# Decoder trunk: gated convolutions, latent attention, paged sample attention, feed-forward

A Trainium2 kernel in raw Bass, and a series of changes to it. Each change is traced through the code, then its result is given.

The kernel carries 1024 prompt tokens and 32 sample tokens through stages that keep activations in SBUF with the channels on the partitions, split into `GROUPS` = 3 column groups of `GW` tokens. Each stage gives each engine that it uses its own queue: DMA queues load weights or cache runs, the tensor queue multiplies into PSUM banks, the scalar and vector queues empty those banks, and gpsimd handles padding, states and gathers. Within a stage, order between instructions on different engines that share a buffer comes from counting semaphores, with each wait naming the number of increments it needs. Most outer loops run through `peeled`, which traces the first pass with Python integers and the rest as a `Fori` loop whose wait counts are computed from the loop register. Buffers such as `slot`, `bank`, `squares` and `work` are reused from pass to pass, so each rewrite has to wait for the last reader.

## The inputs

The reference program's inputs, by name, type and shape:

~~~text
x_prompt: float32 [1, 1024, 1024]
x_sample: float32 [8, 4, 1024]
state_conv_a: float32 [1, 8, 30, 512]
state_conv_b: float32 [1, 8, 2, 512]
cache_kv_latent: float32 [1, 320, 128, 256]
cache_k_rope: float32 [1, 320, 128, 64]
page_table: int32 [8, 32]
mix_pre_gain: float32 [2, 1024]
mix_post_gain: float32 [2, 1024]
ffn_pre_gain: float32 [2, 1024]
ffn_post_gain: float32 [2, 1024]
w_ffn_gate: float32 [2, 1024, 2816]
w_ffn_up: float32 [2, 1024, 2816]
w_ffn_down: float32 [2, 2816, 1024]
w_in_conv: float32 [1, 1024, 2560]
conv_a_w: float32 [1, 31, 512]
conv_a_b: float32 [1, 512]
ln_a_gain: float32 [1, 512]
ln_a_bias: float32 [1, 512]
conv_b_w: float32 [1, 3, 512]
w_out_conv: float32 [1, 1024, 1024]
w_in_mla: float32 [1, 1024, 704]
q_norm_gain: float32 [1, 384]
w_uq: float32 [1, 384, 1536]
kv_norm_gain: float32 [1, 256]
w_uk: float32 [1, 256, 8, 128]
w_uv: float32 [1, 256, 8, 128]
w_o_mla: float32 [1, 1024, 1024]
~~~

## The kernel

This version passes the check below. Parts that the changes do not touch are left out, as marked.

~~~python
from contextlib import ExitStack
import numpy as np
import concourse.bass as bass
from concourse import mybir
F32 = mybir.dt.float32
I32 = mybir.dt.int32
U32 = mybir.dt.uint32
ALU = mybir.AluOpType
ACT = mybir.ActivationFunctionType
AX_X = mybir.AxisListType.X
P = 128
SEQ, DEC_BATCH, DEC_SEQ = 1024, 8, 4
SAMPLE = DEC_BATCH * DEC_SEQ
TOKENS = SEQ + SAMPLE
GROUPS = 3
GW = TOKENS // GROUPS
D = 1024
DC = D // P
D_FF = 2816
FC = D_FF // P
CHAN = 512
CC = CHAN // P
TAPS_A, TAPS_B = 31, 3
PAD_A, PAD_B = TAPS_A - 1, TAPS_B - 1
HEADS = 8
Q_LORA, KV_LORA, ROPE, NOPE, VDIM = 384, 256, 64, 128, 128
QC, LC = Q_LORA // P, KV_LORA // P
QT = SEQ // P
PAGE, PAGES = 128, 32
RUN = 32
RUNS_PER_PAGE = PAGE // RUN
SM_SCALE = float((NOPE + ROPE) ** -0.5)
RMS_EPS, LN_EPS = 1e-6, 1e-5
NEG = -1e30
ROW_MIX_PRE, ROW_MIX_POST, ROW_FFN_PRE, ROW_FFN_POST = 0, 16, 32, 48
ROW_CONV_B = 64
ROW_BIAS_A = ROW_CONV_B + TAPS_B * CC
ROW_LN_G = ROW_BIAS_A + CC
ROW_LN_B = ROW_LN_G + CC
ROW_QN = ROW_LN_B + CC
ROW_KVN = ROW_QN + QC
PARAM_ROWS = ROW_KVN + LC
TAP_ROWS = TAPS_A * CC
def group(t):
    return slice(t * GW, (t + 1) * GW)
def peeled(eng, n, body):
    body(0, True)
    if n > 1:
        with eng.Fori(1, n) as i:
            body(i, False)
# ... lines 51 to 55 left out
def load_stage(nc, c, t):
    with ExitStack() as ctx:
        sb = lambda n, s, d=F32: ctx.enter_context(nc.sbuf_tensor(n, s, d))
        sem = lambda n: nc.alloc_semaphore(n)
# ... lines 60 to 65 left out
        bank = [ctx.enter_context(nc.psum_tensor(f"turn{j}", [P, 512], F32)) for j in range(4)]
# ... lines 67 to 84 left out
        SA = 4 * PAD_A
# ... lines 86 to 91 left out
        def _(sp):
            sp.dma_start(c.ident[:], t["ident"]).then_inc(consts_landed, 16)
            def step(i, first):
                for j in range(2):
                    if not first:
                        sp.wait_ge(turned, 4 * i - 2 + 2 * j)
                    sp.dma_start(rows[j][:], x[2 * i + j]).then_inc(landed[j], 16)
            peeled(sp, QT // 2, step)
# ... lines 100 to 116 left out
            def step(i, first):
                for j in range(2):
                    act.wait_ge(turned, 4 * i + 2 * j + 2)
                    act.copy(c.y[:, 4:8, bass.ts(2 * i + j, P)],
                             bank[2 * j + 1][:].rearrange("p (k n) -> p k n", k=4)).then_inc(kept, 1)
            peeled(act, QT // 2, step)
        @block.gpsimd
        def _(pool):
            pool.memset(c.ones[:], 1.0).then_inc(ones_set, 1)
        @block.vector
        def _(dve):
            def step(i, first):
                for j in range(2):
                    dve.wait_ge(turned, 4 * i + 2 * j + 1)
                    dve.tensor_copy(c.y[:, 0:4, bass.ts(2 * i + j, P)],
                                    bank[2 * j][:].rearrange("p (k n) -> p k n", k=4)).then_inc(small_kept, 1)
            peeled(dve, QT // 2, step)
            for n, (dst, b, w, v) in enumerate(small_out):
                dve.wait_ge(small_turned, n + 1)
                dve.tensor_copy(dst, v(bank[b])).then_inc(small_kept, 1)
        @block.tensor
        def _(pe):
            pe.wait_ge(consts_landed, 16)
            def step(i, first):
                for j in range(2):
                    pe.wait_ge(landed[j], 16 * i + 16)
                    for half in range(2):
                        if not first:
                            if half == 0:
                                pe.wait_ge(small_kept, 2 * i + j - 1)
                            else:
                                pe.wait_ge(kept, 2 * i + j - 1)
                        for k in range(4):
                            mm = pe.transpose(bank[2 * j + half][:, k * P:(k + 1) * P],
                                              rows[j][:, (4 * half + k) * P:(4 * half + k + 1) * P], c.ident[:])
                        mm.then_inc(turned, 1)
# ... lines 153 to 160 left out
def norm_stage(nc, c, tag, rounds):
    R = len(rounds)
    with ExitStack() as ctx:
        sb = lambda n, s, d=F32: ctx.enter_context(nc.sbuf_tensor(f"{n}_{tag}", s, d))
        sem = lambda n: nc.alloc_semaphore(f"{n}_{tag}")
# ... lines 166 to 170 left out
        total = ctx.enter_context(nc.psum_tensor(f"total_{tag}", [P, GW], F32))
        squared, summed = sem("squared"), sem("summed")
        mean_set, root_set, rstd_set = sem("mean_set"), sem("root_set"), sem("rstd_set")
        scaled, applied = sem("scaled"), sem("applied")
        n_scaled = sum(r[1] for r in rounds if r[4] is not None)
        block = ctx.enter_context(nc.Block())
        @block.scalar
        def _(act):
            def step(g, first):
                for j, (src, chunks, col, dst, res) in enumerate(rounds):
                    if j or not first:
                        act.wait_ge(summed, g * R + j)
                    if j:
                        act.wait_ge(applied, g * R + j)
                    act.activation(squares[:, 0:chunks, :], src[:, 0:chunks, bass.ts(g, GW)],
                                   ACT.Square).then_inc(squared, 1)
                    act.wait_ge(mean_set, g * R + j + 1)
                    act.activation(root[:], mean[:], ACT.Sqrt).then_inc(root_set, 1)
            peeled(act, GROUPS, step)
        @block.tensor
        def _(pe):
            def step(g, first):
                for j, (src, chunks, col, dst, res) in enumerate(rounds):
                    pe.wait_ge(squared, g * R + j + 1)
                    if j or not first:
                        pe.wait_ge(mean_set, g * R + j)
                    for k in range(chunks):
                        mm = pe.matmul(total[:], c.ones[:], squares[:, k, :], start=(k == 0), stop=(k == chunks - 1))
                    mm.then_inc(summed, 1)
            peeled(pe, GROUPS, step)
        @block.vector
        def _(dve):
            def step(g, first):
                n = 0
                for j, (src, chunks, col, dst, res) in enumerate(rounds):
                    now = bass.ts(g, GW)
                    dve.wait_ge(summed, g * R + j + 1)
                    if j or not first:
                        dve.wait_ge(root_set, g * R + j)
                    dve.tensor_scalar(mean[:], total[:], 1.0 / (chunks * P), RMS_EPS, ALU.mult, ALU.add).then_inc(mean_set, 1)
                    dve.wait_ge(root_set, g * R + j + 1)
                    dve.reciprocal(rstd[:], root[:]).then_inc(rstd_set, 1)
                    dve.wait_ge(rstd_set, g * R + j + 1)
                    for k in range(chunks):
                        ins = dve.scalar_tensor_tensor(out=(dst if res is None else src)[:, k, now], in0=src[:, k, now],
# ... lines 216 to 220 left out
                    if res is not None:
                        dve.wait_ge(scaled, g * n_scaled + n)
                        ins = dve.tensor_tensor(res[:, 0:chunks, now], res[:, 0:chunks, now], src[:, 0:chunks, now], ALU.add)
                    ins.then_inc(applied, 1)
                    if res is not None and j + 1 < R:
                        dve.wait_ge(applied, g * R + j + 1)
            peeled(dve, GROUPS, step)
def project_stage(nc, c, tag, w, k_chunks, widths, src, dst):
    pairs = sum(x == P for x in widths) // 2
    with ExitStack() as ctx:
        sem = lambda n: nc.alloc_semaphore(f"{n}_{tag}")
        slot = [ctx.enter_context(nc.sbuf_tensor(f"w{j}_{tag}", [P, k_chunks, P], F32)) for j in range(2)]
        bank = [[ctx.enter_context(nc.psum_tensor(f"out{j}{g}_{tag}", [P, GW], F32)) for g in range(GROUPS)] for j in range(2)]
# ... lines 234 to 240 left out
        def _(sp):
            def load(q, j, width, first):
                if not first:
                    sp.wait_ge(done[j], 3 * q)
                sp.dma_start(slot[j][:, :, 0:width], w_view[:, :, bass.ds((2 * q + j) * P, width)]).then_inc(landed[j], 16)
            def step(q, first):
                for j in range(2):
                    load(q, j, P, first)
            peeled(sp, pairs, step)
            for j, width in tail:
                load(pairs, j, width, False)
        @block.tensor
        def _(pe):
            def product(q, j, width, first):
                pe.wait_ge(landed[j], 16 * q + 16)
                for g in range(GROUPS):
                    if not first:
# ... lines 258 to 262 left out
            def step(q, first):
                for j in range(2):
                    product(q, j, P, first)
# ... lines 266 to 269 left out
        def _(act):
            def keep(q, j, width):
                for g in range(GROUPS):
                    act.wait_ge(done[j], 3 * q + g + 1)
                    act.copy(dst[0:width, 2 * q + j, group(g)], bank[j][g][0:width, :]).then_inc(kept[j], 1)
            def step(q, first):
                for j in range(2):
                    keep(q, j, P)
            peeled(act, pairs, step)
            for j, width in tail:
                keep(pairs, j, width)
def conv_stage(nc, c, t, mix):
    A_GATE, A_VAL, B_GATE, C_GATE, B_IN = range(5)
    column = {A_VAL: 0, A_GATE: 1, B_GATE: 2, C_GATE: 3, B_IN: 4}
    with ExitStack() as ctx:
        sb = lambda n, s, d=F32: ctx.enter_context(nc.sbuf_tensor(n, s, d))
        sem = lambda n: nc.alloc_semaphore(n)
        slot = [sb(f"w_in{s}", [P, DC, P]) for s in range(5)]
        sig, bg, cg, bi = (sb(n, [P, TOKENS]) for n in ("a_sigmoid", "b_gate", "c_gate", "b_in"))
        apad = sb("a_prompt", [P, PAD_A + SEQ])
        apad_s = sb("a_sample", [P, DEC_BATCH, PAD_A + DEC_SEQ])
        zpad = sb("z_prompt", [P, PAD_B + SEQ])
        zpad_s = sb("z_sample", [P, DEC_BATCH, PAD_B + DEC_SEQ])
        bank = [[ctx.enter_context(nc.psum_tensor(f"proj{j}{g}", [P, GW], F32)) for g in range(GROUPS)] for j in range(2)]
# ... lines 294 to 300 left out
        LAST = SEQ - (GROUPS - 1) * GW
        TA, TB_ = 2 * TAPS_A, 2 * TAPS_B
        @block.sync
        def _(sp):
            def step(i, first):
                for s in range(5):
                    if not first:
                        sp.wait_ge(done, 15 * i - 15 + 3 * s + 3)
                    sp.dma_start(slot[s][:], w_view[:, :, bass.ds(column[s] * CHAN + i * P, P)]).then_inc(landed[s], 16)
            for i in range(CC):
                step(i, i == 0)
        @block.tensor
        def _(pe):
            def step(i, first):
                for s in range(5):
                    pe.wait_ge(landed[s], 16 * i + 16)
                    for g in range(GROUPS):
                        if s == A_GATE and not first:
# ... lines 319 to 323 left out
                        if s == C_GATE:
                            pe.wait_ge(glu_done, 4 * i + (g + 1 if g < 2 else 4))
                        if s == B_IN:
                            pe.wait_ge(act_kept, 12 * i + 3 + g + 1)
# ... lines 328 to 333 left out
        def _(act):
            def step(i, first):
                for s, out, func in ((A_GATE, sig, ACT.Sigmoid), (B_GATE, bg, ACT.Copy), (C_GATE, cg, ACT.Copy), (B_IN, bi, ACT.Copy)):
                    for g in range(GROUPS):
                        act.wait_ge(done, 15 * i + 3 * s + g + 1)
                        if not first and g == 0:
                            if s == A_GATE:
                                act.wait_ge(glu_done, 4 * i)
                            elif s == B_GATE:
                                act.wait_ge(b_done, i)
                            else:
                                act.wait_ge(z_done, 4 * i)
                        act.activation(out[:, group(g)], bank[s % 2][g][:], func).then_inc(act_kept, 1)
            peeled(act, CC, step)
        @block.gpsimd
        def _(pool):
            pool.memset(apad[:, 0:PAD_A], 0.0).then_inc(pads_zero, 1)
            pool.memset(zpad[:, 0:PAD_B], 0.0).then_inc(pads_zero, 1)
            SA = DEC_BATCH * PAD_A
            def step(i, first):
                if not first:
                    pool.wait_ge(tails_kept, i)
                    pool.wait_ge(tap, TA * i)
                    pool.wait_ge(b_done, i)
                pool.tensor_copy(apad_s[:, :, 0:PAD_A],
                                 c.state[:, i, 0:SA].rearrange("p (b w) -> p b w", b=DEC_BATCH)).then_inc(state_set, 1)
                pool.tensor_copy(zpad_s[:, :, 0:PAD_B],
                                 c.state[:, i, SA:SA + DEC_BATCH * PAD_B].rearrange("p (b w) -> p b w", b=DEC_BATCH)
                                 ).then_inc(state_set, 1)
                pool.wait_ge(glu_done, 4 * i + 4)
                pool.wait_ge(state_set, 2 * i + 2)
                pool.tensor_copy(c.tails[:, i, 0:PAD_A], apad[:, SEQ:SEQ + PAD_A])
                pool.tensor_copy(c.tails[:, i, PAD_A:PAD_A + SA].rearrange("p (b w) -> p b w", b=DEC_BATCH),
                                 apad_s[:, :, DEC_SEQ:DEC_SEQ + PAD_A])
                pool.wait_ge(z_done, 4 * i + 4)
                o = PAD_A + SA
                pool.tensor_copy(c.tails[:, i, o:o + PAD_B], zpad[:, SEQ:SEQ + PAD_B])
                pool.tensor_copy(c.tails[:, i, o + PAD_B:o + PAD_B + DEC_BATCH * PAD_B].rearrange("p (b w) -> p b w", b=DEC_BATCH),
                                 zpad_s[:, :, DEC_SEQ:DEC_SEQ + PAD_B]).then_inc(tails_kept, 1)
            peeled(pool, CC, step)
        @block.vector
        def _(dve):
            def steps_view(x):
                return x.rearrange("p (b s) -> p b s", b=DEC_BATCH)
            def step(i, first):
                if first:
                    dve.wait_ge(pads_zero, 2)
                else:
                    dve.wait_ge(tails_kept, i)
                for g in range(GROUPS):
                    dve.wait_ge(done, 15 * i + 3 * A_VAL + g + 1)
# ... lines 385 to 411 left out
                for w in range(TAPS_B):
                    wcol = c.param[:, bass.ds(ROW_CONV_B + w * CC + i, 1)]
                    for part, (src, out) in enumerate(((zpad[:, w:w + SEQ], mix[:, CC + i, 0:SEQ]),
                                                       (zpad_s[:, :, w:w + DEC_SEQ], steps_view(mix[:, CC + i, SEQ:TOKENS])))):
                        if w == 0:
                            dve.tensor_scalar(out, src, wcol, None, ALU.mult).then_inc(tap_b, 1)
                        else:
                            dve.wait_ge(tap_b, TB_ * i + 2 * w + part - 1)
# ... lines 420 to 423 left out
            peeled(dve, CC, step)
def conv_norm_stage(nc, c, t, mix):
    SA = DEC_BATCH * PAD_A
    HALF = SA // 2
    with ExitStack() as ctx:
        sb = lambda n, s, d=F32: ctx.enter_context(nc.sbuf_tensor(n, s, d))
        sem = lambda n: nc.alloc_semaphore(n)
        squares = sb("ln_squares", [P, CC, GW])
        mean, var, root, rstd = (sb(n, [P, GW]) for n in ("ln_mean", "ln_var", "ln_root", "ln_rstd"))
        total, total2 = (ctx.enter_context(nc.psum_tensor(n, [P, GW], F32)) for n in ("ln_total", "ln_total2"))
        bank = [ctx.enter_context(nc.psum_tensor(f"state_out{j}", [P, 512], F32)) for j in range(5)]
        out_ap, out_bp = sb("new_a_prompt", [PAD_A, CHAN]), sb("new_b_prompt", [PAD_B, CHAN])
        out_as = sb("new_a_sample", [HALF, 2, CHAN])
# ... lines 437 to 443 left out
        @block.tensor
        def _(pe):
            for n, (at, width, out) in enumerate(pieces):
                for k in range(CC):
                    mm = pe.transpose(bank[n][0:width, k * P:(k + 1) * P], c.tails[:, k, at:at + width], c.ident[:])
                mm.then_inc(turned, 1)
            def step(g, first):
                if not first:
                    pe.wait_ge(mean_set, g)
                for k in range(CC):
                    mm = pe.matmul(total[:], c.ones[:], mix[:, k, bass.ts(g, GW)], start=(k == 0), stop=(k == CC - 1))
                mm.then_inc(summed, 1)
                pe.wait_ge(squared, g + 1)
                for k in range(CC):
                    mm = pe.matmul(total2[:], c.ones[:], squares[:, k, :], start=(k == 0), stop=(k == CC - 1))
                mm.then_inc(summed2, 1)
            peeled(pe, GROUPS, step)
        @block.scalar
        def _(act):
            def step(g, first):
                act.wait_ge(centred, 4 * g + 4)
                act.activation(squares[:], mix[:, 0:CC, bass.ts(g, GW)], ACT.Square).then_inc(squared, 1)
                act.wait_ge(var_set, g + 1)
                act.activation(root[:], var[:], ACT.Sqrt).then_inc(root_set, 1)
            peeled(act, GROUPS, step)
            def step(g, first):
                act.wait_ge(scaled, 4 * g + 4)
                for k in range(CC):
                    act.activation(mix[:, k, bass.ts(g, GW)], mix[:, k, bass.ts(g, GW)], ACT.Silu,
                                   bias=c.param[:, ROW_LN_B + k:ROW_LN_B + k + 1],
                                   scale=c.param[:, ROW_LN_G + k:ROW_LN_G + k + 1]).then_inc(silu_done, 1)
            peeled(act, GROUPS, step)
        @block.vector
        def _(dve):
            for n, (at, width, out) in enumerate(pieces):
                dve.wait_ge(turned, n + 1)
                dve.tensor_copy(out, bank[n][0:width, :]).then_inc(kept, 1)
            def step(g, first):
                now = bass.ts(g, GW)
                dve.wait_ge(summed, g + 1)
                dve.tensor_scalar(mean[:], total[:], 1.0 / CHAN, None, ALU.mult).then_inc(mean_set, 1)
                dve.wait_ge(mean_set, g + 1)
                for k in range(CC):
                    dve.tensor_tensor(mix[:, k, now], mix[:, k, now], mean[:], ALU.subtract).then_inc(centred, 1)
                dve.wait_ge(summed2, g + 1)
                dve.tensor_scalar(var[:], total2[:], 1.0 / CHAN, LN_EPS, ALU.mult, ALU.add).then_inc(var_set, 1)
                dve.wait_ge(root_set, g + 1)
                dve.reciprocal(rstd[:], root[:]).then_inc(rstd_set, 1)
                dve.wait_ge(rstd_set, g + 1)
                for k in range(CC):
                    dve.tensor_tensor(mix[:, k, now], mix[:, k, now], rstd[:], ALU.mult).then_inc(scaled, 1)
            peeled(dve, GROUPS, step)
        @block.sync
        def _(sp):
            sp.wait_ge(kept, len(pieces))
            sp.dma_start(t["new_conv_a_prompt"].rearrange("l b w c -> (l b w) c"), out_ap[:]).then_inc(stored, 16)
            a_s = t["new_conv_a_sample"].rearrange("l b w c -> (l b w) c")
            for j in range(2):
                sp.dma_start(a_s[j * HALF:(j + 1) * HALF, :], out_as[:, j, :]).then_inc(stored, 16)
            sp.dma_start(t["new_conv_b_prompt"].rearrange("l b w c -> (l b w) c"), out_bp[:]).then_inc(stored, 16)
            sp.dma_start(t["new_conv_b_sample"].rearrange("l b w c -> (l b w) c"), out_bs[:]).then_inc(stored, 16)
            sp.wait_ge(stored, 80)
def ffn_stage(nc, c, layer, t):
    NB = DC * GROUPS
    with ExitStack() as ctx:
        sb = lambda n, s, d=F32: ctx.enter_context(nc.sbuf_tensor(f"{n}{layer}", s, d))
        sem = lambda n: nc.alloc_semaphore(f"{n}{layer}")
        ps = lambda n, s: ctx.enter_context(nc.psum_tensor(f"{n}{layer}", s, F32))
        w_gate, w_up, w_down = sb("w_gate", [P, DC, P]), sb("w_up", [P, DC, P]), sb("w_down", [P, D])
        silu, hidden = sb("silu", [P, TOKENS]), sb("hidden", [P, TOKENS])
        gate_bank = [ps(f"gate_bank{g}_", [P, GW]) for g in range(GROUPS)]
        up_bank = [ps(f"up_bank{g}_", [P, GW]) for g in range(GROUPS)]
        down_bank = [ps(f"down_bank{j}_", [P, GW]) for j in range(2)]
# ... lines 517 to 525 left out
        def _(sp):
            def load_gate(f):
                sp.dma_start(w_gate[:], gate_view[:, :, bass.ds(f * P, P)]).then_inc(gate_landed, 16)
            def load_up(f):
                sp.dma_start(w_up[:], up_view[:, :, bass.ds(f * P, P)]).then_inc(up_landed, 16)
            load_gate(0)
            load_up(0)
            def step(f, first):
                sp.wait_ge(gate_done, 3 * f + 3)
                load_gate(f + 1)
                if not first:
                    sp.wait_ge(down_done, NB * f)
                sp.dma_start(w_down[:], down_view[f]).then_inc(down_landed, 16)
                sp.wait_ge(up_done, 3 * f + 3)
                load_up(f + 1)
# ... lines 541 to 544 left out
        def _(pe):
            def down(f):
                pe.wait_ge(down_landed, 16 * f + 16)
                for m in range(DC):
                    for g in range(GROUPS):
# ... lines 550 to 553 left out
                        pe.matmul(down_bank[n % 2][:], w_down[:, m * P:(m + 1) * P], hidden[:, group(g)],
                                  start=True, stop=True).then_inc(down_done, 1)
            def half(f, first, landed, weights, bank, used, done):
                pe.wait_ge(landed, 16 * f + 16)
                for g in range(GROUPS):
                    if not first:
# ... lines 560 to 563 left out
            def step(f, first):
                half(f, first, gate_landed, w_gate, gate_bank, silu_done, gate_done)
                if not first:
                    down(f - 1)
                half(f, first, up_landed, w_up, up_bank, hidden_set, up_done)
# ... lines 569 to 571 left out
        def _(act):
            def step(f, first):
                for g in range(GROUPS):
                    act.wait_ge(gate_done, 3 * f + g + 1)
                    if not first:
                        act.wait_ge(hidden_set, 3 * f - 2 + g)
                    act.activation(silu[:, group(g)], gate_bank[g][:], ACT.Silu).then_inc(silu_done, 1)
            peeled(act, FC, step)
# ... lines 580 to 593 left out
            def step(f, first):
                if not first:
                    add(f - 1)
                for g in range(GROUPS):
                    dve.wait_ge(up_done, 3 * f + g + 1)
                    dve.wait_ge(silu_done, 3 * f + g + 1)
                    dve.tensor_tensor(hidden[:, group(g)], up_bank[g][:], silu[:, group(g)], ALU.mult).then_inc(hidden_set, 1)
            peeled(dve, FC, step)
            add(FC - 1)
def latent_stage(nc, c, t, k):
    with ExitStack() as ctx:
        sb = lambda n, s, d=F32: ctx.enter_context(nc.sbuf_tensor(n, s, d))
        sem = lambda n: nc.alloc_semaphore(n)
        by_cos, by_sin = sb("key_by_cos", [ROPE, GROUPS, GW]), sb("key_by_sin", [ROPE, GROUPS, GW])
        key_rows = sb("key_rows", [P, QT + 1, ROPE])
        rot = [ctx.enter_context(nc.psum_tensor(f"key_rotated{g}", [P, GW], F32)) for g in range(GROUPS)]
        bank = [ctx.enter_context(nc.psum_tensor(f"latent_turn{j}", [P, 512], F32)) for j in range(2)]
# ... lines 611 to 616 left out
        def _(act):
            act.dma_start(k.cos[:], t["rope_cos"]).then_inc(consts, 16)
            act.dma_start(k.sin[:], t["rope_sin"]).then_inc(consts, 16)
            act.dma_start(k.swap[:], t["rope_swap"]).then_inc(consts, 16)
            act.dma_start(k.causal[:], t["causal"]).then_inc(consts, 16)
        @block.tensor
        def _(pe):
            pe.wait_ge(consts, 64)
            for g in range(GROUPS):
                pe.matmul(rot[g][:], k.swap[:], raw[0:ROPE, group(g)], start=True, stop=True).then_inc(rotated, 1)
            pe.wait_ge(key_set, GROUPS)
            for i in range(QT + 1):
                if i >= 2:
                    pe.wait_ge(kept, 2 * i - 2)
                width = P if i < QT else SAMPLE
                cols = slice(i * P, i * P + width)
                for l in range(LC):
                    pe.transpose(bank[i % 2][0:width, l * P:(l + 1) * P], k.latent[:, l, cols], c.ident[:])
                pe.transpose(bank[i % 2][0:width, KV_LORA:KV_LORA + ROPE], k.key[:, cols],
                             c.ident[0:ROPE, 0:ROPE]).then_inc(turned, 1)
# ... lines 637 to 656 left out
        def _(sp):
            sp.wait_ge(kept, 2 * QT + 2)
            sp.dma_start(t["new_kv_latent_prompt"].rearrange("l b (n p) d -> p (l b n) d", p=P), k.rows[:, 0:QT, :]).then_inc(stored, 16)
            sp.dma_start(t["new_kv_latent_sample"].rearrange("l b s d -> (l b s) d"), k.rows[0:SAMPLE, QT, :]).then_inc(stored, 16)
            sp.dma_start(t["new_k_rope_prompt"].rearrange("l b (n p) d -> p (l b n) d", p=P), key_rows[:, 0:QT, :]).then_inc(stored, 16)
            sp.dma_start(t["new_k_rope_sample"].rearrange("l b s d -> (l b s) d"), key_rows[0:SAMPLE, QT, :]).then_inc(stored, 16)
            sp.wait_ge(stored, 64)
ORDER = ["S0", "S1", "T0", "S2", "T1", "S3", "T2", "S4", "T3", "L0", "S5", "T4", "V0", "S6", "T5", "S7", "T6", "T7", "L1", "V1"]
def banks_of(i):
    return [list(range(a, min(a + 4, i + 1))) for a in range(0, i + 1, 4)]
def attention_stage(nc, c, t, k, cq):
    with ExitStack() as ctx:
        sb = lambda n, s, d=F32: ctx.enter_context(nc.sbuf_tensor(n, s, d))
        sem = lambda n: nc.alloc_semaphore(n)
        ps = lambda n, s: ctx.enter_context(nc.psum_tensor(n, s, F32))
# ... lines 672 to 690 left out
        MISC = {}
# ... lines 692 to 705 left out
        M = len(MISC)
        assert M % 2 == 0
        SUMS = GROUPS + 2 * LC
# ... lines 709 to 712 left out
        def _(sp):
            def step(h, first):
                if not first:
                    sp.wait_ge(misc_done, M * h - M + MISC["uk", LC - 1] + 1)
                sp.dma_start(w_uk[:], uk_view[:, :, bass.ds(h * NOPE, NOPE)]).then_inc(uk_landed, 16)
                if not first:
                    sp.wait_ge(misc_done, M * h - M + MISC["rope", GROUPS - 1] + 1)
                sp.dma_start(w_q[:], w_uq[:, :, bass.ds(h * (NOPE + ROPE), NOPE + ROPE)]).then_inc(q_landed, 16)
                if not first:
                    sp.wait_ge(misc_done, M * h)
                sp.dma_start(w_uv[:], uv_view[:, :, bass.ds(h * VDIM, VDIM)]).then_inc(uv_landed, 16)
            peeled(sp, HEADS, step)
# ... lines 725 to 820 left out
        def _(dve):
            def step(h, first):
                for g in range(GROUPS):
                    dve.wait_ge(misc_kept, M * h + MISC["rope", g] + 1)
                    dve.tensor_tensor(by_cos[:, g, :], q_raw[:, group(g)], k.cos[:, group(g)], ALU.mult).then_inc(cos_done, 1)
                    dve.wait_ge(sum_done, SUMS * h + g + 1)
# ... lines 827 to 834 left out
                def maximum(i):
                    n = QT * h + i + 1
                    dve.wait_ge(scored, n)
                    own = slice(i * P, (i + 1) * P)
                    dve.tensor_tensor(score[i % 2][:, own], score[i % 2][:, own], k.causal[:], ALU.add).then_inc(masked, 1)
                    dve.wait_ge(masked, n)
                    dve.tensor_reduce(top[:, i:i + 1], score[i % 2][:, 0:(i + 1) * P], AX_X, ALU.max).then_inc(topped, 1)
                    dve.wait_ge(topped, n)
                    dve.tensor_scalar(bias[:, i:i + 1], top[:, i:i + 1], -SM_SCALE, None, ALU.mult).then_inc(biased, 1)
                def normalise(i):
                    n = QT * h + i + 1
                    dve.wait_ge(exp_done, n)
                    dve.reciprocal(inv[:, i:i + 1], total[:, i:i + 1]).then_inc(inverted, 1)
                    dve.wait_ge(inverted, n)
                    dve.tensor_scalar(prob[i % 2][:, 0:(i + 1) * P], prob[i % 2][:, 0:(i + 1) * P], inv[:, i:i + 1], None,
                                      ALU.mult).then_inc(prob_set, 1)
# ... lines 851 to 861 left out
def sample_stage(nc, c, t):
    CG = RUN // 4
    KEYS = RUN * P
    ROWS = HEADS * DEC_SEQ
    with ExitStack() as ctx:
        sb = lambda n, s, d=F32: ctx.enter_context(nc.sbuf_tensor(n, s, d))
        sem = lambda n: nc.alloc_semaphore(n)
        ps = lambda n, s: ctx.enter_context(nc.psum_tensor(n, s, F32))
        pages, run_ids = sb("pages", [P, DEC_BATCH], I32), sb("run_ids", [P, DEC_BATCH], U32)
        offset = sb("run_offset", [P, 1])
        new_mask = sb("new_mask", [ROWS, DEC_BATCH, SAMPLE])
        latent = [sb(f"cache_latent{j}", [P, RUN * KV_LORA]) for j in range(2)]
        rope = [sb(f"cache_rope{j}", [P, RUN * ROPE]) for j in range(2)]
        probT = sb("sample_prob_turned", [P, RUN + 1, ROWS])
        q_b, qr_b = sb("q_lat_batch", [P, LC, HEADS, DEC_SEQ]), sb("q_rope_batch", [ROPE, HEADS, DEC_SEQ])
# ... lines 877 to 883 left out
        consts, ids_set = sem("s_consts"), sem("ids_set")
        landed = [[sem(f"latent{j}_landed"), sem(f"rope{j}_landed")] for j in range(2)]
        batch_done, q_set = sem("batch_done"), sem("q_set")
        turned, act_kept, dve_kept = sem("keys_turned"), sem("keys_kept_act"), sem("keys_kept_dve")
        scored, score_kept, topped, biased = sem("s_scored"), sem("s_score_kept"), sem("s_topped"), sem("s_biased")
        exp_done, prob_set, p_turned, p_kept = sem("s_exp_done"), sem("s_prob_set"), sem("s_p_turned"), sem("s_p_kept")
        o_kept, inverted = sem("s_o_kept"), sem("s_inverted")
        block = ctx.enter_context(nc.Block())
        cache_l = t["cache_kv_latent"].rearrange("l n (r s) d -> (l n r) (s d)", s=RUN)
        cache_r = t["cache_k_rope"].rearrange("l n (r s) d -> (l n r) (s d)", s=RUN)
        @block.sync
        def _(sp):
            sp.dma_start(pages[:], t["pages"]).then_inc(consts, 16)
            sp.dma_start(offset[:], t["run_offset"]).then_inc(consts, 16)
            sp.dma_start(new_mask[:], t["new_mask"]).then_inc(consts, 16)
        @block.gpsimd
        def _(pool):
            pool.wait_ge(ids_set, 1)
            for b in range(DEC_BATCH):
                j = b % 2
                if b >= 2:
                    pool.wait_ge(batch_done, b - 1)
                for dst, src, n in ((latent[j], cache_l, 0), (rope[j], cache_r, 1)):
                    pool.indirect_dma_start(dst[:], None, src, bass.IndirectOffsetOnAxis(ap=run_ids[:, b:b + 1], axis=0)
                                            ).then_inc(landed[j][n], 16)
        @block.tensor
        def _(pe):
            def batch(q, j, first):
                b = 2 * q + j
                pe.wait_ge(landed[j][0], 16 * q + 16)
                pe.wait_ge(landed[j][1], 16 * q + 16)
                pe.wait_ge(q_set, 2 * b + 2)
                def turn_keys(n):
# ... lines 917 to 929 left out
                for n in range(CG + 1):
# ... lines 931 to 938 left out
                    for l in range(LC):
                        pe.matmul(score[:, 0:width], q_b[:, l].rearrange("p h s -> p (h s)"),
                                  keysT[n % 2][:, l, :] if n < CG else c.new_latent[:, l, :], start=(l == 0), stop=False)
                    pe.matmul(score[:, 0:width], qr_b[:].rearrange("p h s -> p (h s)"),
                              keysT[n % 2][0:ROPE, 2, :] if n < CG else c.new_key[:], start=False, stop=True).then_inc(scored, 1)
                pe.wait_ge(prob_set, b + 1)
                for a in range(2):
                    if a:
                        pe.wait_ge(p_kept, 3 * b + 1)
                    elif not first:
                        pe.wait_ge(o_kept, b)
                    for r in range(16):
                        mm = pe.matmul(work[:, r * ROWS:(r + 1) * ROWS], s_all[:, (16 * a + r) * P:(16 * a + r + 1) * P],
                                       c.ident[0:ROWS, 0:ROWS], start=True, stop=True)
                    if a:
                        mm = pe.matmul(score[0:SAMPLE, 0:ROWS], s_all[:, KEYS:KEYS + SAMPLE], c.ident[0:ROWS, 0:ROWS],
                                       start=True, stop=True)
                    mm.then_inc(p_turned, 1)
                pe.wait_ge(p_kept, 3 * b + 3)
                for l in range(LC):
                    for r in range(RUN):
                        pe.matmul(work[:, l * ROWS:(l + 1) * ROWS], latent[j][:, r * KV_LORA + l * P:r * KV_LORA + (l + 1) * P],
                                  probT[:, r, :], start=(r == 0), stop=False)
                    mm = pe.matmul(work[:, l * ROWS:(l + 1) * ROWS], c.new_rows[:, l * P:(l + 1) * P],
                                   probT[0:SAMPLE, RUN, :], start=False, stop=True)
                mm.then_inc(batch_done, 1)
            def step(q, first):
                for j in range(2):
                    batch(q, j, first and j == 0)
            peeled(pe, DEC_BATCH // 2, step)
        @block.scalar
        def _(act):
            def step(q, first):
                for j in range(2):
                    b = 2 * q + j
                    for n in range(CG):
                        act.wait_ge(turned, CG * b + n + 1)
                        if not (first and j == 0 and n < 2):
                            act.wait_ge(scored, (CG + 1) * b + n - 1 if n >= 2 else (CG + 1) * b + n - 2)
                        for a, rows in ((0, P), (2, ROPE)):
                            act.copy(keysT[n % 2][0:rows, a, :], turn[n % 2][a][0:rows, :]).then_inc(act_kept, 1)
                    act.wait_ge(biased, b + 1)
                    act.activation(s_all, s_all, ACT.Exp, bias=bias[:], scale=SM_SCALE, accum_out=total[:]).then_inc(exp_done, 1)
            peeled(act, DEC_BATCH // 2, step)
        @block.vector
        def _(dve):
            dve.wait_ge(consts, 48)
            dve.tensor_scalar(run_ids[:], pages[:], float(RUNS_PER_PAGE), offset[:], ALU.mult, ALU.add).then_inc(ids_set, 1)
            def batch(q, j, first):
                b = 2 * q + j
                for dst, src in ((q_b, c.q_lat_s[:, :, :, bass.ds(b * DEC_SEQ, DEC_SEQ)]),
                                 (qr_b, c.q_rope_s[:, :, bass.ds(b * DEC_SEQ, DEC_SEQ)])):
                    dve.tensor_copy(dst[:], src).then_inc(q_set, 1)
                for n in range(CG + 1):
                    if n < CG:
                        dve.wait_ge(turned, CG * b + n + 1)
                        if not (first and n < 2):
                            dve.wait_ge(scored, (CG + 1) * b + n - 1 if n >= 2 else (CG + 1) * b + n - 2)
                        dve.tensor_copy(keysT[n % 2][:, 1, :], turn[n % 2][1][:]).then_inc(dve_kept, 1)
                    if n >= 1:
# ... lines 999 to 1003 left out
                dve.wait_ge(score_kept, (CG + 1) * b + CG + 1)
                dve.tensor_scalar(bias[:], top[:], -SM_SCALE, None, ALU.mult).then_inc(biased, 1)
                dve.wait_ge(exp_done, b + 1)
                dve.reciprocal(inv[:], total[:]).then_inc(inverted, 1)
                dve.wait_ge(inverted, b + 1)
                dve.tensor_scalar(s_all, s_all, inv[:], None, ALU.mult).then_inc(prob_set, 1)
                for a in range(2):
                    dve.wait_ge(p_turned, 2 * b + a + 1)
                    dve.tensor_copy(probT[:, 16 * a:16 * a + 16, :], work[:].rearrange("p (r q) -> p r q", r=16)).then_inc(p_kept, 1)
                dve.tensor_copy(probT[0:SAMPLE, RUN, :], score[0:SAMPLE, 0:ROWS]).then_inc(p_kept, 1)
                dve.wait_ge(batch_done, b + 1)
# ... lines 1015 to 1026 left out
            def step(q, first):
                for j in range(2):
                    batch(q, j, first and j == 0)
            peeled(dve, DEC_BATCH // 2, step)
def sample_value_stage(nc, c, t):
    with ExitStack() as ctx:
        sem = lambda n: nc.alloc_semaphore(n)
        w_uv = ctx.enter_context(nc.sbuf_tensor("w_uv_all", [P, LC, HEADS * VDIM], F32))
        bank = ctx.enter_context(nc.psum_tensor("value_bank", [P, HEADS, SAMPLE], F32))
# ... lines 1036 to 1038 left out
        def _(sp):
            sp.dma_start(w_uv[:], t["w_uv"].rearrange("l (k p) h n -> p (l k) (h n)", p=P)).then_inc(landed, 16)
        @block.tensor
        def _(pe):
            pe.wait_ge(landed, 16)
            for h in range(HEADS):
                for l in range(LC):
                    mm = pe.matmul(bank[:, h, :], w_uv[:, l, h * VDIM:(h + 1) * VDIM], c.o_lat_s[:, l, h, :],
                                   start=(l == 0), stop=(l == LC - 1))
            mm.then_inc(done, 1)
        @block.vector
        def _(dve):
            dve.wait_ge(done, 1)
            dve.tensor_copy(c.h[:, :, SEQ:TOKENS], bank[:]).then_inc(kept, 1)
def store_stage(nc, c, t):
    with ExitStack() as ctx:
        sem = lambda n: nc.alloc_semaphore(n)
        rows = ctx.enter_context(nc.sbuf_tensor("out_rows", [P, 2, D], F32))
        bank = [ctx.enter_context(nc.psum_tensor(f"out_bank{j}", [P, 512], F32)) for j in range(4)]
# ... lines 1058 to 1063 left out
        def _(pe):
            for i, width in tiles:
                for half in range(2):
                    if i >= 2:
                        pe.wait_ge(kept, 2 * i - 3 + half)
                    for n in range(4):
                        mm = pe.transpose(bank[2 * (i % 2) + half][0:width, n * P:(n + 1) * P],
                                          c.y[:, 4 * half + n, i * P:i * P + width], c.ident[:])
                    mm.then_inc(turned, 1)
        @block.vector
        def _(dve):
            for i, width in tiles:
                for half in range(2):
                    dve.wait_ge(turned, 2 * i + half + 1)
                    if i >= 2:
                        dve.wait_ge(stored[i % 2], 16 * (i // 2))
                    dve.tensor_copy(rows[0:width, i % 2, half * 512:(half + 1) * 512],
                                    bank[2 * (i % 2) + half][0:width, :]).then_inc(kept, 1)
        @block.sync
        def _(sp):
            for i, width in tiles:
                sp.wait_ge(kept, 2 * i + 2)
                out = y[i] if i < QT else t["y_sample"].rearrange("b s d -> (b s) d")
                sp.dma_start(out, rows[0:width, i % 2, :]).then_inc(stored[i % 2], 16)
            sp.wait_ge(stored[0], 16 * 5)
            sp.wait_ge(stored[1], 16 * 4)
def trunk(nc, t):
    c = Chip()
    start = nc.snapshot_sems()
    with ExitStack() as ctx:
        sb = lambda n, s, d=F32: ctx.enter_context(nc.sbuf_tensor(n, s, d))
# ... lines 1095 to 1097 left out
        SA = DEC_BATCH * PAD_A
        with ExitStack() as conv:
            csb = lambda n, s, d=F32: conv.enter_context(nc.sbuf_tensor(n, s, d))
# ... lines 1101 to 1116 left out
        with ExitStack() as mla:
            msb = lambda n, s, d=F32: mla.enter_context(nc.sbuf_tensor(n, s, d))
# ... lines 1119 to 1135 left out
_OUTS = [("y_prompt", (1, SEQ, D)), ("y_sample", (DEC_BATCH, DEC_SEQ, D)),
# ... lines 1137 to 1140 left out
def _constants():
# ... lines 1142 to 1144 left out
    pos = np.concatenate([np.arange(SEQ), np.tile(PAGES * PAGE + np.arange(DEC_SEQ), DEC_BATCH)]).astype(f)
# ... lines 1146 to 1154 left out
    return {
        "ident": np.eye(P, dtype=f),
        "rope_cos": np.ascontiguousarray(np.tile(np.cos(ang), (2, 1))),
        "rope_sin": np.ascontiguousarray(np.tile(np.sin(ang), (2, 1))),
# ... lines 1159 to 1163 left out
def kernel(**inputs):
# ... lines 1165 to 1171 left out
    for name, a in given.items():
        arrays[f"in_{name}"] = a
        t[name] = nc.dram_tensor(f"in_{name}", a.shape, mybir.dt.from_np(a.dtype), kind="ExternalInput").ap()
    for name, shape in _OUTS:
        t[name] = nc.dram_tensor(f"out_{name}", shape, F32, kind="ExternalOutput").ap()
# ... lines 1177 to 1180 left out
~~~

## The check

Each version is built for the chip and then run in the instruction-level simulator with its race detector on. The run must end, and the outputs must be finite and agree with the reference within bounds. A version can fail by a data race (a PSUM bank conflict among them), a semaphore race, a deadlock, NaN or inf, wrong values, a read of memory that it has not written, or a refusal by the build. The simulator fills memory that was never written with NaN and refuses most reads of bytes that still belong to an earlier tile.

## Change 1, to the kernel above

~~~diff
--- before.py
+++ after.py
@@ -176,37 +176,32 @@
         block = ctx.enter_context(nc.Block())
         @block.scalar
         def _(act):
-            def step(g, first):
+            with act.Fori(0, GROUPS) as g:
                 for j, (src, chunks, col, dst, res) in enumerate(rounds):
-                    if j or not first:
-                        act.wait_ge(summed, g * R + j)
+                    act.wait_ge(summed, g * R + j)
                     if j:
                         act.wait_ge(applied, g * R + j)
                     act.activation(squares[:, 0:chunks, :], src[:, 0:chunks, bass.ts(g, GW)],
                                    ACT.Square).then_inc(squared, 1)
                     act.wait_ge(mean_set, g * R + j + 1)
                     act.activation(root[:], mean[:], ACT.Sqrt).then_inc(root_set, 1)
-            peeled(act, GROUPS, step)
         @block.tensor
         def _(pe):
-            def step(g, first):
+            with pe.Fori(0, GROUPS) as g:
                 for j, (src, chunks, col, dst, res) in enumerate(rounds):
                     pe.wait_ge(squared, g * R + j + 1)
-                    if j or not first:
-                        pe.wait_ge(mean_set, g * R + j)
+                    pe.wait_ge(mean_set, g * R + j)
                     for k in range(chunks):
                         mm = pe.matmul(total[:], c.ones[:], squares[:, k, :], start=(k == 0), stop=(k == chunks - 1))
                     mm.then_inc(summed, 1)
-            peeled(pe, GROUPS, step)
         @block.vector
         def _(dve):
-            def step(g, first):
+            with dve.Fori(0, GROUPS) as g:
                 n = 0
                 for j, (src, chunks, col, dst, res) in enumerate(rounds):
                     now = bass.ts(g, GW)
                     dve.wait_ge(summed, g * R + j + 1)
-                    if j or not first:
-                        dve.wait_ge(root_set, g * R + j)
+                    dve.wait_ge(root_set, g * R + j)
                     dve.tensor_scalar(mean[:], total[:], 1.0 / (chunks * P), RMS_EPS, ALU.mult, ALU.add).then_inc(mean_set, 1)
                     dve.wait_ge(root_set, g * R + j + 1)
                     dve.reciprocal(rstd[:], root[:]).then_inc(rstd_set, 1)
@@ -224,7 +219,6 @@
                     ins.then_inc(applied, 1)
                     if res is not None and j + 1 < R:
                         dve.wait_ge(applied, g * R + j + 1)
-            peeled(dve, GROUPS, step)
 def project_stage(nc, c, tag, w, k_chunks, widths, src, dst):
     pairs = sum(x == P for x in widths) // 2
     with ExitStack() as ctx:
@@ -447,9 +441,8 @@
                 for k in range(CC):
                     mm = pe.transpose(bank[n][0:width, k * P:(k + 1) * P], c.tails[:, k, at:at + width], c.ident[:])
                 mm.then_inc(turned, 1)
-            def step(g, first):
-                if not first:
-                    pe.wait_ge(mean_set, g)
+            with pe.Fori(0, GROUPS) as g:
+                pe.wait_ge(mean_set, g)
                 for k in range(CC):
                     mm = pe.matmul(total[:], c.ones[:], mix[:, k, bass.ts(g, GW)], start=(k == 0), stop=(k == CC - 1))
                 mm.then_inc(summed, 1)
@@ -457,22 +450,19 @@
                 for k in range(CC):
                     mm = pe.matmul(total2[:], c.ones[:], squares[:, k, :], start=(k == 0), stop=(k == CC - 1))
                 mm.then_inc(summed2, 1)
-            peeled(pe, GROUPS, step)
         @block.scalar
         def _(act):
-            def step(g, first):
+            with act.Fori(0, GROUPS) as g:
                 act.wait_ge(centred, 4 * g + 4)
                 act.activation(squares[:], mix[:, 0:CC, bass.ts(g, GW)], ACT.Square).then_inc(squared, 1)
                 act.wait_ge(var_set, g + 1)
                 act.activation(root[:], var[:], ACT.Sqrt).then_inc(root_set, 1)
-            peeled(act, GROUPS, step)
-            def step(g, first):
+            with act.Fori(0, GROUPS) as g:
                 act.wait_ge(scaled, 4 * g + 4)
                 for k in range(CC):
                     act.activation(mix[:, k, bass.ts(g, GW)], mix[:, k, bass.ts(g, GW)], ACT.Silu,
                                    bias=c.param[:, ROW_LN_B + k:ROW_LN_B + k + 1],
                                    scale=c.param[:, ROW_LN_G + k:ROW_LN_G + k + 1]).then_inc(silu_done, 1)
-            peeled(act, GROUPS, step)
         @block.vector
         def _(dve):
             for n, (at, width, out) in enumerate(pieces):
~~~

The peeled first passes in `norm_stage`, and those of the tensor and scalar queues in `conv_norm_stage`, become `Fori(0, GROUPS)` loops whose waits run on every pass. Two things are to be checked: whether each wait that was skipped on the first pass asks there for a count its semaphore already has, and whether `squares`, `total` and `mean` are rewritten on later passes only after their readers have finished.

For g and j both zero, the newly unguarded waits of `norm_stage` on `summed`, `mean_set` and `root_set` all compute `g * R + j` = 0; for j of 1 or more the old guard ran them already. In `conv_norm_stage`, `pe.wait_ge(mean_set, g)` computes 0 at g = 0. A count is never below 0, so no queue is held. Three trips replace one plus two, and the totals of increments stay.

Number the rounds r = `g * R + j`. `squares` is rewritten once `summed` is r, an increment on the last matmul of round r - 1; the Trainium skill's page "TensorE: Matmul & The Clock Gate" states that matmuls complete in program order. `total` restarts once `mean_set` is r, from the `tensor_scalar` that read it. `mean` is rewritten once `root_set` is r, from the Sqrt that read it.

In `conv_norm_stage`, `total` waits for `mean_set` at g. The vector queue leaves pass g - 1 only after `summed2` reaches g, which follows the reads of `mean` (through `centred` and `squared`) and of `squares`; pass g's Square needs later `centred` counts.

Verdict: it passes the check.

Result: the version passed the check.

## Change 2, on top of change 1

~~~diff
--- before.py
+++ after.py
@@ -301,8 +301,7 @@
                     if not first:
                         sp.wait_ge(done, 15 * i - 15 + 3 * s + 3)
                     sp.dma_start(slot[s][:], w_view[:, :, bass.ds(column[s] * CHAN + i * P, P)]).then_inc(landed[s], 16)
-            for i in range(CC):
-                step(i, i == 0)
+            peeled(sp, CC, step)
         @block.tensor
         def _(pe):
             def step(i, first):
@@ -468,7 +467,7 @@
             for n, (at, width, out) in enumerate(pieces):
                 dve.wait_ge(turned, n + 1)
                 dve.tensor_copy(out, bank[n][0:width, :]).then_inc(kept, 1)
-            def step(g, first):
+            with dve.Fori(0, GROUPS) as g:
                 now = bass.ts(g, GW)
                 dve.wait_ge(summed, g + 1)
                 dve.tensor_scalar(mean[:], total[:], 1.0 / CHAN, None, ALU.mult).then_inc(mean_set, 1)
@@ -482,7 +481,6 @@
                 dve.wait_ge(rstd_set, g + 1)
                 for k in range(CC):
                     dve.tensor_tensor(mix[:, k, now], mix[:, k, now], rstd[:], ALU.mult).then_inc(scaled, 1)
-            peeled(dve, GROUPS, step)
         @block.sync
         def _(sp):
             sp.wait_ge(kept, len(pieces))
@@ -855,9 +853,9 @@
     ROWS = HEADS * DEC_SEQ
     with ExitStack() as ctx:
         sb = lambda n, s, d=F32: ctx.enter_context(nc.sbuf_tensor(n, s, d))
-        sem = lambda n: nc.alloc_semaphore(n)
+        sem = lambda n: ctx.enter_context(nc.semaphore(n))
         ps = lambda n, s: ctx.enter_context(nc.psum_tensor(n, s, F32))
-        pages, run_ids = sb("pages", [P, DEC_BATCH], I32), sb("run_ids", [P, DEC_BATCH], U32)
+        pages, run_ids = sb("pages", [P, DEC_BATCH], I32), sb("run_ids", [P, DEC_BATCH], I32)
         offset = sb("run_offset", [P, 1])
         new_mask = sb("new_mask", [ROWS, DEC_BATCH, SAMPLE])
         latent = [sb(f"cache_latent{j}", [P, RUN * KV_LORA]) for j in range(2)]
@@ -877,8 +875,10 @@
         turned, act_kept, dve_kept = sem("keys_turned"), sem("keys_kept_act"), sem("keys_kept_dve")
         scored, score_kept, topped, biased = sem("s_scored"), sem("s_score_kept"), sem("s_topped"), sem("s_biased")
         exp_done, prob_set, p_turned, p_kept = sem("s_exp_done"), sem("s_prob_set"), sem("s_p_turned"), sem("s_p_kept")
-        o_kept, inverted = sem("s_o_kept"), sem("s_inverted")
+        o_kept, inverted, ids_copied = sem("s_o_kept"), sem("s_inverted"), sem("ids_copied")
+        cur_ids = sb("current_ids", [P, 2], I32)
         block = ctx.enter_context(nc.Block())
+        RPB = 3
         cache_l = t["cache_kv_latent"].rearrange("l n (r s) d -> (l n r) (s d)", s=RUN)
         cache_r = t["cache_k_rope"].rearrange("l n (r s) d -> (l n r) (s d)", s=RUN)
         @block.sync
@@ -889,13 +889,16 @@
         @block.gpsimd
         def _(pool):
             pool.wait_ge(ids_set, 1)
-            for b in range(DEC_BATCH):
-                j = b % 2
-                if b >= 2:
-                    pool.wait_ge(batch_done, b - 1)
-                for dst, src, n in ((latent[j], cache_l, 0), (rope[j], cache_r, 1)):
-                    pool.indirect_dma_start(dst[:], None, src, bass.IndirectOffsetOnAxis(ap=run_ids[:, b:b + 1], axis=0)
-                                            ).then_inc(landed[j][n], 16)
+            def step(q, first):
+                for j in range(2):
+                    if not first:
+                        pool.wait_ge(batch_done, 2 * q - 1 + j)
+                    ids = cur_ids[:, j:j + 1]
+                    pool.tensor_copy(ids, run_ids[:, bass.ds(2 * q + j, 1)]).then_inc(ids_copied, 1)
+                    pool.wait_ge(ids_copied, 2 * q + j + 1)
+                    pool.indirect_dma_start(latent[j][:], None, cache_l, bass.IndirectOffsetOnAxis(ap=ids.bitcast(U32), axis=0)).then_inc(landed[j][0], 16)
+                    pool.indirect_dma_start(rope[j][:], None, cache_r, bass.IndirectOffsetOnAxis(ap=ids.bitcast(U32), axis=0)).then_inc(landed[j][1], 16)
+            peeled(pool, DEC_BATCH // 2, step)
         @block.tensor
         def _(pe):
             def batch(q, j, first):
@@ -932,19 +935,19 @@
                     pe.matmul(score[:, 0:width], qr_b[:].rearrange("p h s -> p (h s)"),
                               keysT[n % 2][0:ROPE, 2, :] if n < CG else c.new_key[:], start=False, stop=True).then_inc(scored, 1)
                 pe.wait_ge(prob_set, b + 1)
-                for a in range(2):
-                    if a:
-                        pe.wait_ge(p_kept, 3 * b + 1)
-                    elif not first:
+                for a in range(RPB):
+                    if not (first and a == 0):
+                        pe.wait_ge(p_kept, RPB * b + a)
+                    if a == 0 and not first:
                         pe.wait_ge(o_kept, b)
-                    for r in range(16):
-                        mm = pe.matmul(work[:, r * ROWS:(r + 1) * ROWS], s_all[:, (16 * a + r) * P:(16 * a + r + 1) * P],
-                                       c.ident[0:ROWS, 0:ROWS], start=True, stop=True)
-                    if a:
-                        mm = pe.matmul(score[0:SAMPLE, 0:ROWS], s_all[:, KEYS:KEYS + SAMPLE], c.ident[0:ROWS, 0:ROWS],
-                                       start=True, stop=True)
+                    if a < 2:
+                        for r in range(16):
+                            mm = pe.transpose(work[:, r * ROWS:(r + 1) * ROWS], s_all[:, (16 * a + r) * P:(16 * a + r + 1) * P],
+                                              c.ident[0:ROWS, 0:ROWS])
+                    else:
+                        mm = pe.transpose(work[0:SAMPLE, 0:ROWS], s_all[:, KEYS:KEYS + SAMPLE], c.ident[0:ROWS, 0:ROWS])
                     mm.then_inc(p_turned, 1)
-                pe.wait_ge(p_kept, 3 * b + 3)
+                pe.wait_ge(p_kept, RPB * b + RPB)
                 for l in range(LC):
                     for r in range(RUN):
                         pe.matmul(work[:, l * ROWS:(l + 1) * ROWS], latent[j][:, r * KV_LORA + l * P:r * KV_LORA + (l + 1) * P],
~~~

Two loops in other stages are rolled, and `sample_stage` gets scoped semaphores, gathers indexed through `cur_ids`, and a tensor queue that turns probabilities in three `RPB` rounds through `work`. Two things are to be checked: whether `cur_ids[:, j:j + 1]` is rewritten only after both gathers using it have finished, and whether the vector queue's `p_turned` counts and its source for `probT[0:SAMPLE, RUN, :]` match the three rounds.

Batch b = 2q + j rewrites `cur_ids[:, j:j + 1]` after `batch_done` reaches `2 * q - 1 + j`, which is b - 1 and includes batch b - 2, the last user of that column. The tensor queue began batch b - 2 by waiting for both `landed[j]` semaphores, so both gathers had finished. This place holds.

The tensor queue now raises `p_turned` three times per batch, while the vector queue still waits for `2 * b + a + 1`. Batch 0 leaves `p_turned` at 3 and `p_kept` at 3. In batch 1 the vector queue's first copy out of `work` asks for 3 and is let through by batch 0's third round. The tensor queue's first transposes of batch 1 into `work` ask for `prob_set` 2, raised just before that copy, `p_kept` 3, already there, and `o_kept` 1, which precedes the copy. Nothing orders that read of `work` against this write.

A second fault is that `probT[0:SAMPLE, RUN, :]` still comes from `score`, which no longer receives turned probabilities. Those wrong values show only when outputs are compared, after the race.

Verdict: it fails with a data race.

Result: the version failed with a data race.

~~~text
PsumBankConflict: PSUM bank conflict (core 0): PE WRITE(s_work) and the earlier DVE READ(s_work) both use PSUM bank 7, partitions 0-31, and nothing orders them: the earlier instruction is DVE instruction #1680 and engine PE is only synchronized with DVE instructions through #1679. Two engines may not access one 2048-byte PSUM bank within the same 32-partition quadrant at the same time, reads included and whether or not their bytes overlap (here partitions 0-127 on DVE and 0-127 on PE): the bank is one single-ported RAM per partition and the hardware does not arbitrate. On trn2 the NEFF runs to completion and NRT reports TRAINIUM_NC_ERROR_TYPE_PSUM_COLLISION (NRT_EXEC_COMPLETED_WITH_ERR, code 1004), a colliding read can return corrupted data and a colliding Activation or DVE write is mostly dropped; measured for every pairing of a PE write, an Activation read or write and a DVE read or write in one block, clean across quadrants and across banks. Order the two with a semaphore wait, or put them on different banks. (neuron-cc's scheduler fences such pairs, in a pass concourse does not run; Tile serializes the accesses to each PSUM bank.)
[cut]
~~~

## Change 3, on top of change 1

~~~diff
--- before.py
+++ after.py
@@ -301,8 +301,7 @@
                     if not first:
                         sp.wait_ge(done, 15 * i - 15 + 3 * s + 3)
                     sp.dma_start(slot[s][:], w_view[:, :, bass.ds(column[s] * CHAN + i * P, P)]).then_inc(landed[s], 16)
-            for i in range(CC):
-                step(i, i == 0)
+            peeled(sp, CC, step)
         @block.tensor
         def _(pe):
             def step(i, first):
@@ -468,7 +467,7 @@
             for n, (at, width, out) in enumerate(pieces):
                 dve.wait_ge(turned, n + 1)
                 dve.tensor_copy(out, bank[n][0:width, :]).then_inc(kept, 1)
-            def step(g, first):
+            with dve.Fori(0, GROUPS) as g:
                 now = bass.ts(g, GW)
                 dve.wait_ge(summed, g + 1)
                 dve.tensor_scalar(mean[:], total[:], 1.0 / CHAN, None, ALU.mult).then_inc(mean_set, 1)
@@ -482,7 +481,6 @@
                 dve.wait_ge(rstd_set, g + 1)
                 for k in range(CC):
                     dve.tensor_tensor(mix[:, k, now], mix[:, k, now], rstd[:], ALU.mult).then_inc(scaled, 1)
-            peeled(dve, GROUPS, step)
         @block.sync
         def _(sp):
             sp.wait_ge(kept, len(pieces))
~~~

The weight loads of `conv_stage` move from an unrolled Python loop to `peeled`, and the vector loop of `conv_norm_stage` becomes a `Fori` over all groups. Two things are to be checked: whether the `done` count computed from the loop register keeps `slot[s]` intact until its last matmul has read it, and whether `mean`, `var` and `rstd` are rewritten only after the previous pass has read them.

The readers' waits, such as `act.wait_ge(done, 15 * i + 3 * s + g + 1)`, number `done` as 15 increments per pass, three per slot. The third one for slot s in pass i - 1 is number 15(i - 1) + 3s + 3, exactly what `15 * i - 15 + 3 * s + 3` computes. `peeled` starts its register at 1, so the counts run from 3 to 45 over the three looped passes. Matmuls finish in program order, so slot s has been read when its load starts.

The vector body of `conv_norm_stage` has no use of `first`, and its counts at g = 0 start at 1. The subtractions that read `mean` raise `centred`, which leads through Square and `squared` to `summed2`, awaited before the pass ends. `var` is read by the Sqrt behind `root_set`, awaited too. `rstd` is read by the four closing multiplications; before the next `reciprocal` the queue waits for the `mean_set` increment of the next pass's first `tensor_scalar`, which stands behind those four, and the Trainium skill's page "PSUM — Partial Sum Buffer" states that the VectorE queue is strict FIFO. All three are rewritten after their reads.

Verdict: it passes the check.

Result: the version passed the check.

## Change 4, on top of change 3

~~~diff
--- before.py
+++ after.py
@@ -277,7 +277,7 @@
     column = {A_VAL: 0, A_GATE: 1, B_GATE: 2, C_GATE: 3, B_IN: 4}
     with ExitStack() as ctx:
         sb = lambda n, s, d=F32: ctx.enter_context(nc.sbuf_tensor(n, s, d))
-        sem = lambda n: nc.alloc_semaphore(n)
+        sem = lambda n: ctx.enter_context(nc.semaphore(n))
         slot = [sb(f"w_in{s}", [P, DC, P]) for s in range(5)]
         sig, bg, cg, bi = (sb(n, [P, TOKENS]) for n in ("a_sigmoid", "b_gate", "c_gate", "b_in"))
         apad = sb("a_prompt", [P, PAD_A + SEQ])
@@ -345,7 +345,6 @@
             SA = DEC_BATCH * PAD_A
             def step(i, first):
                 if not first:
-                    pool.wait_ge(tails_kept, i)
                     pool.wait_ge(tap, TA * i)
                     pool.wait_ge(b_done, i)
                 pool.tensor_copy(apad_s[:, :, 0:PAD_A],
@@ -420,7 +419,7 @@
     HALF = SA // 2
     with ExitStack() as ctx:
         sb = lambda n, s, d=F32: ctx.enter_context(nc.sbuf_tensor(n, s, d))
-        sem = lambda n: nc.alloc_semaphore(n)
+        sem = lambda n: ctx.enter_context(nc.semaphore(n))
         squares = sb("ln_squares", [P, CC, GW])
         mean, var, root, rstd = (sb(n, [P, GW]) for n in ("ln_mean", "ln_var", "ln_root", "ln_rstd"))
         total, total2 = (ctx.enter_context(nc.psum_tensor(n, [P, GW], F32)) for n in ("ln_total", "ln_total2"))
@@ -495,7 +494,7 @@
     NB = DC * GROUPS
     with ExitStack() as ctx:
         sb = lambda n, s, d=F32: ctx.enter_context(nc.sbuf_tensor(f"{n}{layer}", s, d))
-        sem = lambda n: nc.alloc_semaphore(f"{n}{layer}")
+        sem = lambda n: ctx.enter_context(nc.semaphore(f"{n}{layer}"))
         ps = lambda n, s: ctx.enter_context(nc.psum_tensor(f"{n}{layer}", s, F32))
         w_gate, w_up, w_down = sb("w_gate", [P, DC, P]), sb("w_up", [P, DC, P]), sb("w_down", [P, D])
         silu, hidden = sb("silu", [P, TOKENS]), sb("hidden", [P, TOKENS])
~~~

Semaphores in `conv_stage`, `conv_norm_stage` and `ffn_stage` become scoped to their stage, and the gpsimd queue of `conv_stage` no longer waits on `tails_kept`. Two things are to be checked: whether a semaphore released by one stage reads zero when a later stage receives it, and whether the copies from `apad_s` and `zpad_s` into `c.tails` are ordered before the next pass overwrites those buffers.

`sem` now enters each semaphore into the stage's `ctx`, so `conv_stage` gives its own back only when that `ExitStack` closes, behind all of the stage's instructions. What a later stage reads in them has no bearing on what happens inside `conv_stage`.

The gpsimd queue's copies into `c.tails` read `zpad_s` columns 4 to 5 and `apad_s` columns 4 to 33. Its next pass writes `zpad_s` columns 0 to 1, which are disjoint, and `apad_s` columns 0 to 29, which overlap on 4 to 29. The `apad_s` read carries no increment; the only one after it is `tails_kept`, on the pass's last copy. At i = 1 the queue now waits for `tap` 62 and `b_done` 1, counts of pass 0, and the vector queue's pass 0 opens on `pads_zero`, not on `tails_kept`. So the write of `apad_s` in pass 1 has no wait behind pass 0's read.

By the Trainium skill's "GPSIMD Engine Reference", each core starts an instruction after its own share of the previous one, and both copies stay on their partitions, so a chip would keep these bytes; the race detector requires the wait.

Verdict: it fails with a data race.

Result: the version failed with a data race.

~~~text
RaceCondition: Single-core race (core 0)
WRITE(a_sample) without proper synchronization with prior op READ(a_sample) which is Pool instruction #11, but this WRITE is only synchronized with Pool instructions through #9.
Prior Instruction I-918 :  PL TensorCopy out=[dt.float32@state_tails_set+30:[[1152, 128], [1, 240]]] in=[dt.float32@a_sample_set+4:[[272, 128], [34, 8], [1, 30]]] 
Current Instruction I-931 :  PL TensorCopy out=[dt.float32@a_sample_set:[[272, 128], [34, 8], [1, 30]]] in=[dt.float32@states_set:R[Pool_tmp_936][[1024, 128], [1, 240]]]  update:S[state_set]++1
Prior Instruction Traceback:
  File
~~~
